# A change to a kernel

A Trainium2 kernel in raw Bass. Each change is traced through the code before it is run; then its result is given, and at the end why.

## The inputs

From the reference program:

~~~python
D_MODEL = 1024
BATCH = 1
SEQ = 1024
DEPTH = 2
CHUNK = 64
HEAD_DIM = 64
A_HEADS = 8
A_LEFT_CHUNKS = 8
A_BAND = (A_LEFT_CHUNKS + 1) * CHUNK
A_MAX_REL = 128
A_WIDTH = A_HEADS * HEAD_DIM
B_HEADS = 8
B_KV_HEADS = 2
B_WINDOW = 128
B_LEFT_CHUNKS = B_WINDOW // CHUNK - 1
B_BAND = (B_LEFT_CHUNKS + 1) * CHUNK
B_WIDTH = B_HEADS * HEAD_DIM
B_KV_WIDTH = B_KV_HEADS * HEAD_DIM
D_FF = ((8 * D_MODEL // 3 + 255) // 256) * 256
ROPE_THETA = 10000.0
EPS = 1e-6
NEG_INF = -1e30
IN_WIDTH = 3 * A_WIDTH + B_WIDTH + 2 * B_KV_WIDTH + 2 * D_MODEL
kernel_name = "hybrid_chunk_relbias_swa_sink_gated"
_drawn_inputs = setup_inputs
def setup_inputs(seed: int = 0) -> dict:
    key = jax.random.key(seed)
    ks = jax.random.split(key, 14)
    f32 = jnp.float32
    nrm = lambda k, shape, sc: jax.random.normal(k, shape, f32) * sc
    return {
        "x": nrm(ks[0], (BATCH, SEQ, D_MODEL), 1.0),
        "g_mix": 1.0 + nrm(ks[1], (DEPTH, D_MODEL), 0.02),
        "w_in": nrm(ks[2], (DEPTH, D_MODEL, IN_WIDTH), D_MODEL ** -0.5),
        "b_gate": nrm(ks[3], (DEPTH, 2 * D_MODEL), 0.01),
        "rel_table": nrm(ks[4], (DEPTH, 2 * A_MAX_REL + 1, A_HEADS), 0.5),
        "sinks": nrm(ks[5], (DEPTH, B_HEADS), 0.5),
        "w_branch_a": nrm(ks[6], (DEPTH, A_WIDTH, D_MODEL), A_WIDTH ** -0.5),
        "w_branch_b": nrm(ks[7], (DEPTH, B_WIDTH, D_MODEL), B_WIDTH ** -0.5),
        "w_out": nrm(ks[8], (DEPTH, D_MODEL, D_MODEL), D_MODEL ** -0.5),
        "g_ffn": 1.0 + nrm(ks[9], (DEPTH, D_MODEL), 0.02),
        "w_gate_up": nrm(ks[10], (DEPTH, D_MODEL, 2 * D_FF), D_MODEL ** -0.5),
        "w_down": nrm(ks[11], (DEPTH, D_FF, D_MODEL), D_FF ** -0.5),
        "g_final": 1.0 + nrm(ks[12], (D_MODEL,), 0.02),
    }
def setup_inputs(seed=0):
    import zlib
    import numpy as np
    out = dict(_drawn_inputs(seed))
    spreads = {}
    factors = {'g_mix': 8.0, 'b_gate': 8.0, 'sinks': 8.0, 'g_ffn': 2.674, 'g_final': 2.888}
    for name, (base, spread) in spreads.items():
        noise = np.random.default_rng([zlib.crc32(name.encode()), seed]).standard_normal(out[name].shape)
        drawn = base * np.exp(spread * noise) if base else spread * noise
        out[name] = __import__('jax').numpy.asarray(drawn.astype(out[name].dtype))
    for name, factor in factors.items():
        out[name] = (out[name] * factor).astype(out[name].dtype)
    return out
~~~

## The kernel

This version passes the check below. Parts that the changes do not touch are left out, as marked.

~~~python
from contextlib import ExitStack
import concourse.bass as bass
from concourse import mybir
F32 = mybir.dt.float32
F32R = mybir.dt.float32r
ALU = mybir.AluOpType
ACT = mybir.ActivationFunctionType
P = 128
SEQ = 1024
D = 1024
DEPTH = 2
KT = D // P
HALF = 512
NHALF = SEQ // HALF
CHUNK = 64
HD = 64
HEADS = 8
FIRST_PIECE = 2 * P
NPROBS = 3
NSTAT = 8
GROUPS = 4
NBLK = SEQ // P
A_BLOCKS = 5
A_COLS = A_BLOCKS * P
# ... lines 25 to 32 left out
PRODUCTS = 7
# ... lines 34 to 51 left out
IN_GATES = 3
GATE_TILES = 2 * (KT - IN_GATES)
LIN_TILES = 2 + 4 * GROUPS + 3 * KT + KT
TILES = GATE_TILES + 2 * KT
GATE_HALVES = NHALF * GATE_TILES
# ... lines 57 to 59 left out
UNITS_PER_GROUP = 4 * NBLK
UNITS = GROUPS * UNITS_PER_GROUP
PHASE = UNITS_PER_GROUP // 2
PHASES = 2 * GROUPS
IN_TILES = (("qa", 0), ("ka", 0), ("va", 0), ("vb", 0), ("kb", 0), ("qb", 0)) + tuple(
    kind for g in range(1, GROUPS) for kind in (("qa", g), ("ka", g), ("va", g), ("qb", g))) + tuple(
    ("gate", which) for n in range(IN_GATES) for which in range(2))
QKV_PAIRS = len(IN_TILES) // 2 - IN_GATES
IN_PAIRS = len(IN_TILES) // 2
IN_STEPS = PRODUCTS * IN_PAIRS
IN_FIRST = ((0, 2, 1, 3, 4, 5, 6), (0, 1, 3, 4, 2, 5, 6))
IN_ORDER = tuple(tuple((q, i) for i in first for q in range(2)) + tuple((q, i) for q in range(2, IN_PAIRS) for i in range(PRODUCTS))
                 for first in IN_FIRST)
# ... lines 73 to 90 stand in the diff
    if kind == "gate":
        return gate_tile(t - 2 * QKV_PAIRS)
    if g == 0:
        return ("qa", "ka", "kb", "vb", "qb", "va").index(kind)
    return 2 + 4 * g + ("qa", "ka", "qb", "va").index(kind)
def gate_tile(t):
    first = 2 * QKV_PAIRS
    n, which = divmod(t, 2)
    return first + which + (0 if n == 0 else 3 * n - 1 if n < KT - 1 else LIN_TILES - KT - 2 - first)
def lin_tile(t):
    first = 2 * QKV_PAIRS
    if t < GATE_TILES:
        return gate_tile(2 * IN_GATES + t)
    n = t - GATE_TILES
# ... lines 105 to 117 stand in the diff
FILL_A = ((3, 3, 3, 3, 2, 2, 2, 2, 2, 2, 2, 2, 1, 1, 1, 1), (2, 1, 1, 1, 1, 1, 1, 0, 1, 0, 1, 0, 1, 0, 1, 0))
FILL_B = (18, 18, 18, 14)
def fill_rate(s):
    phase, r = divmod(s, PHASE)
    g = phase // 2
    if phase % 2 == 0:
        return FILL_A[min(g, 1)][r]
    return FILL_B[g] * (r + 1) // PHASE - FILL_B[g] * r // PHASE
def fill_before(s):
    return FILL_FIRST + sum(fill_rate(j) for j in range(s))
def fill_steps(s):
    return [divmod(j, KT) for j in range(fill_before(s), fill_before(s + 1))] if 0 <= s < UNITS else []
FILL_END = {i: -1 for i in range(FILL_FIRST // KT)}
FILL_END.update({i: s for s in range(UNITS) for i, k in fill_steps(s) if k == KT - 1})
FILL_START = {0: -1}
FILL_START.update({i // NHALF: s for s in range(UNITS) for i, k in fill_steps(s) if k == 0 and i % NHALF == 0})
def unit(u):
    g, r = divmod(u, UNITS_PER_GROUP)
    return "AB"[r // PHASE], g, r % 2, r % PHASE // 2
def number_b(u):
    g, r = divmod(u, UNITS_PER_GROUP)
    return g * PHASE + r - PHASE + 1
def raw_slot(t):
    return 1 if t <= GATE_TILES + 1 else t % 2
# ... lines 142 to 184 left out
def build(nc, x_t, w_lin, w_gu, w_dn_a, w_dn_b, gains, gate_bias, rel, sink_in, rope_in, consts_in, out_t):
    ctx = ExitStack()
    with ctx:
        def sem(name):
            return ctx.enter_context(nc.semaphore(name))
# ... lines 190 to 195 left out
        RING, TAB = R + 72 * KB, R + 96 * KB
        x_sb = at("x_sb", [P, KT, SEQ], F32, X)
        x_dram = nc.dram_tensor("x_saved", (P, KT, SEQ), F32, kind="Internal").ap()
        in_dram = nc.dram_tensor("in_saved", (2 * IN_PAIRS, NHALF, P, HALF), F32, kind="Internal").ap()
# ... lines 200 to 215 left out
        ka_hi = [at(f"ka_hi{e}", [P, SEQ], F32R, 32 * KB + 4 * KB * e) for e in range(2)]
        ka_lo = [at(f"ka_lo{e}", [P, SEQ], F32R, 40 * KB + 4 * KB * e) for e in range(2)]
        kb_hi = [at(f"kb_hi{e}", [P, SEQ], F32R, 160 * KB + 4 * KB * e) for e in range(2)]
        kb_lo = [at(f"kb_lo{e}", [P, SEQ], F32R, 53 * KB + 4 * KB * e) for e in range(2)]
        va = at("va", [P, NBLK, P], F32, 132 * KB)
        vb = at("vb", [P, NBLK, P], F32, 106 * KB)
        stage = [at(f"stage{i}", [P, HALF], F32, 140 * KB + 2 * KB * i) for i in range(2)]
# ... lines 223 to 267 left out
        rope = at("rope", [P, 2, SEQ], F32, TAB)
        ident = at("ident", [P, P], F32, TAB + 8 * KB)
# ... lines 270 to 279 left out
        ps = ctx.enter_context(nc.psum_tensor("ps", [P, 8, HALF], F32))
        flat = ps[:, :, :].rearrange("p b n -> p (b n)")
        def bank(b):
            return ps[:, b, :]
# ... lines 284 to 293 stand in the diff
            return x_sb[:, k, 0:HALF], x_sb[:, k, HALF:SEQ], x_sb[:, XK + k, 0:HALF], x_sb[:, XK + k, HALF:SEQ]
        def turned_sum(L, k):
# ... lines 296 to 376 left out
        stage_loaded = [sem("stage_loaded0"), sem("stage_loaded1")]
        swap_loaded = sem("swap_loaded")
        logit_kept = [sem("logit_kept0"), sem("logit_kept1")]
        gates_past = sem("gates_past")
# ... lines 381 to 387 stand in the diff
        rope_loaded = sem("rope_loaded")
        rope_step = sem("rope_step")
        rope_ready = sem("rope_ready")
        v_turned = sem("v_turned")
        v_ready = sem("v_ready")
# ... lines 393 to 395 left out
        scores_free = sem("scores_free")
        turned = sem("turned")
        turned_ready = sem("turned_ready")
# ... lines 399 to 404 left out
        pair_ready = sem("pair_ready")
# ... lines 406 to 487 left out
        def _(sp):
            sp.dma_start(gain[:, :, :], gains).then_inc(gain_loaded, 16)
            def load(L, t):
                slot = raw_slot(t)
                if t == 0:
                    sp.wait_ge(in_done, in_number(L, IN_PAIRS - 1, 1))
                elif t <= GATE_TILES + 1:
                    sp.wait_ge(tile_ready, L * TILES + t)
                elif t == GATE_TILES + 2:
                    for kept in logit_kept:
                        sp.wait_ge(kept, 16 * (L + 1) * (GATE_HALVES // 2))
                else:
                    sp.wait_ge(tile_ready, L * TILES + t - 1)
                src = w_lin[L * LIN_TILES + lin_tile(t)]
                sp.dma_start(w_raw[slot][:, :, :].rearrange("p k n -> p (k n)"), src).then_inc(tile_loaded[slot], 16)
# ... lines 503 to 507 left out
            def load_in_tile(L, q, t):
                src = w_lin[L * LIN_TILES + in_tile(2 * q + t)]
                dst = w_quarter[q][:, 2 * t:2 * t + 2, :, :].rearrange("p b k n -> p (b k n)")
                sp.dma_start(dst, src).then_inc(in_loaded[q] if t else in_early[q], 16)
            def first_x(j):
                for k in range(XK):
                    rows, cols = k + XK * (j // 2), slice(j % 2 * HALF, (j % 2 + 1) * HALF)
                    sp.dma_start(x_sb[:, rows, cols], x_t[:, rows, cols]).then_inc(x_loaded[j], 16)
# ... lines 516 to 527 left out
            def keep_in(L, q, j):
# ... lines 529 to 532 left out
                if q < QKV_PAIRS:
                    dst = in_dram[2 * q + j // 2, 1 - j % 2]
                else:
                    dst = gate_dram[q - QKV_PAIRS, 1 - j % 2, j // 2]
# ... lines 537 to 552 stand in the diff
                        sp.wait_ge(rope_sum, L * ROPES + rank(c))
                    for quad in range(4):
                        other = quad ^ 1
                        sp.dma_start(swapped[32 * quad:32 * quad + 32, :], in_dram[t, half, 32 * other:32 * other + 32, :]) \
                          .then_inc(swap_loaded, 16)
# ... lines 558 to 561 left out
            def load_gates(L, n, half):
                if n == 0:
                    sp.wait_ge(scores_done, (L + 1) * UNITS)
                elif n == 1:
                    sp.wait_ge(rope_ready, (L + 1) * ROPES)
# ... lines 567 to 623 left out
            for L in range(DEPTH):
                if L == 0:
                    load_first(0)
                    for dst, src in ((ident[:, :], consts_in[:, 0:P]), (b_mask[:, :], consts_in[:, P:P + B_COLS]),
                                     (gbias[:, :], gate_bias), (sinks[:, :], sink_in)):
                        sp.dma_start(dst, src).then_inc(consts_loaded, 16)
# ... lines 630 to 640 left out
                load(L, 0)
                keep_in(L, IN_PAIRS - 1, 0)
                load_half(L, 0)
                load_half(L, 1)
                keep_in(L, IN_PAIRS - 1, 3)
                load_half(L, 2)
                keep_in(L, IN_PAIRS - 1, 2)
# ... lines 648 to 653 stand in the diff
                for s in range(UNITS + 3):
                    for c in range(CONV_AHEAD, len(CONV)):
                        if s == load_at(c):
                            load_half(L, c)
# ... lines 658 to 667 stand in the diff
                load(L, GATE_TILES + 1)
                for i in range(FILL_HALVES, GATE_HALVES):
                    keep_logit(L, i)
                load(L, GATE_TILES + 2)
                load(L, GATE_TILES + 3)
                for n in range(2, KT):
                    for half in range(NHALF):
                        load_gates(L, n, half)
                    load(L, GATE_TILES + 2 + n)
# ... lines 677 to 732 left out
        def _(pe):
# ... lines 734 to 740 left out
            def tokens(half):
                return slice(half * HALF, (half + 1) * HALF)
# ... lines 743 to 792 left out
            def project(L, q, i):
# ... lines 794 to 809 left out
                for k in range(XK):
                    if q == 0:
                        pe.wait_ge(in_op_made, op_number(L, i, k))
                    mm = product(out, up_hi[s % PRODUCTS][:, k, :], up_lo[s % PRODUCTS][:, k, :], in_hi[i][:, k, :], in_lo[i][:, k, :],
                                 k == 0 and i in (0, 1, 4), k == XK - 1)
                mm.then_inc(in_done, 1)
            def project_all(L):
                for s, (q, i) in enumerate(IN_ORDER[min(L, 1)]):
# ... lines 818 to 820 left out
                    if L > 0 and s == 9:
# ... lines 822 to 853 stand in the diff
            def turn(L, u):
                mixer, g, e, p = unit(u)
# ... lines 856 to 863 stand in the diff
                    mm = pe.transpose(t_ps[:, j * P:(j + 1) * P], probs[u % NPROBS][:, (first + j) * P:(first + j + 1) * P],
                                      ident[:, :])
                mm.then_inc(turned, 1)
            def weigh(L, u):
                mixer, g, e, p = unit(u)
                nb = key_blocks(mixer, p)
# ... lines 870 to 876 stand in the diff
                    pe.wait_ge(head_free, n - 1)
                for j in range(nb):
                    mm = pe.matmul(o_ps[n % 2][:, e * HD:(e + 1) * HD], probs_t[u % 2][:, j * P:(j + 1) * P], v[:, p + 1 - nb + j, e * HD:(e + 1) * HD],
                                   start=(j == 0), stop=(j == nb - 1))
                mm.then_inc(head_done, 1)
# ... lines 882 to 889 stand in the diff
                t, half = divmod(i, NHALF)
# ... lines 891 to 899 left out
                mm = three(bank(i % 2), t % 2, k, h, low, k == 0, k == KT - 1, half == 0 and k == 0)
                if k == KT - 1:
                    mm.then_inc(gate_done, 1)
            def last_gates(L):
                t = GATE_TILES - 1
                for part in range(2):
                    for half in range(NHALF):
# ... lines 907 to 910 left out
                        for j in range(XK):
                            k = j if part else XK + j
                            h, low = h_block(k, half)
                            mm = three(bank(half), t % 2, k, h, low, part == 0 and j == 0, part == 1 and j == XK - 1,
                                       part == 0 and half == 0 and j == 0)
                        if part == 1:
                            mm.then_inc(gate_done, 1)
                    if part == 0:
                        mm.then_inc(gates_past, 1)
            def attention(L):
# ... lines 921 to 942 stand in the diff
                    pe.wait_ge(mix_ready, L * NHALF * KT + NHALF * n + half + 1)
                    for which in range(2):
                        for k in range(XK):
# ... lines 946 to 948 left out
                            mm = three(bank(4 + 2 * half + which), n % 2, j, o_hi[j][:, tokens(half)], o_lo[j][:, tokens(half)],
                                       k == 0, k == XK - 1, half == 0 and which == 0 and k == 0)
                    mm.then_inc(branch_done, 1)
            def project_out(L, n):
                s = n % 2
                pe.wait_ge(tile_ready, L * TILES + TILES - KT + n + 1)
                for half in range(NHALF):
                    pe.wait_ge(x_mid, L * NHALF * KT + NHALF * n + half + 1)
                    for k in range(KT):
                        if n == 0:
                            pe.wait_ge(m_ready, L * MIX_PARTS + NHALF * k + half + 1)
                        mm = three(bank(2 * s + half), s, k, m_hi[:, k, tokens(half)], m_lo[:, k, tokens(half)],
                                   k == 0, k == KT - 1, half == 0 and k == 0)
                    mm.then_inc(out_proj_done, 1)
# ... lines 963 to 1031 left out
        def _(act):
            def tokens(half):
                return slice(half * HALF, (half + 1) * HALF)
# ... lines 1035 to 1094 left out
            def square_in(L, j):
# ... lines 1096 to 1107 left out
                act.activation(sq_buffer(L, j)[:, :], src, ACT.Square).then_inc(sq_ready, 1)
            def save_x(L, quarter):
                rows, cols = slice(quarter // 2 * XK, quarter // 2 * XK + XK), tokens(quarter % 2)
                act.wait_ge(*quarter_made(L, quarter, XK - 1))
                act.dma_start(x_dram[:, rows, cols], x_sb[:, rows, cols]).then_inc(x22_saved if quarter == 3 else x_saved, 16)
            def rms(n):
                act.wait_ge(col_done, n + 2)
                act.activation(rms_col[:, :], bank(5 if n % 2 else 1)[:, 0:NBLK], ACT.Sqrt, bias=eps[:, :], scale=1.0 / D).then_inc(rms_ready, 1)
            def take_rstd(n):
                act.wait_ge(rstd_done, n + 1)
                first = 6 * HALF if n % 2 else 0
                act.activation(rstd[:, :], flat[:, first:first + SEQ], ACT.Copy).then_inc(rstd_ready, 1)
            def load_rel(L, g):
                for e in range(2):
                    for r in range(2):
                        rows, cols = slice(r * 64, r * 64 + 64), slice(r * 64, r * 64 + 9 * CHUNK)
                        act.dma_start(rel_sb[rows, e, cols], rel[L * HEADS + 2 * g + e, rows, cols]).then_inc(rel_loaded, 16)
# ... lines 1125 to 1131 stand in the diff
                        act.wait_ge(in_kept[2], in_kept_at(L, 1))
                        if L > 0:
# ... lines 1134 to 1159 stand in the diff
                act.wait_ge(rope_sum, L * ROPES + rank(c) + 1)
                if kind == "qb" and g > 0 and half == 0:
                    act.wait_ge(scores_done, L * UNITS + g * UNITS_PER_GROUP)
                for e in range(2):
                    rows, others = slice(e * HD, (e + 1) * HD), slice((1 - e) * HD, (2 - e) * HD)
                    if kind == "qb":
                        op = act.activation(qbs[e][rows, cols], stage[c % 2][rows, :], ACT.Copy)
                    else:
# ... lines 1168 to 1180 stand in the diff
                c0, c1 = score_columns(mixer, p)
                act.wait_ge(scores_free, L * UNITS + u + 2)
                st = stat[:, u % NSTAT, :]
                buf = probs[u % NPROBS]
                if mixer == "B":
                    sink = sinks[:, bass.ds(L * HEADS + g + GROUPS * e, 1)]
                    act.activation(st[:, 4:5], sink, ACT.Exp, bias=st[:, 0:1])
                act.activation(buf[:, c0:c1], buf[:, c0:c1], ACT.Exp, bias=st[:, 0:1], scale=-1.0, accum_out=st[:, 3:4]).then_inc(softened, 1)
            def take_turned(L, u):
                mixer, _, _, p = unit(u)
                cols = key_blocks(mixer, p) * P
                act.wait_ge(turned, L * UNITS + u + 1)
                if u >= 2:
                    act.wait_ge(head_done, L * UNITS + u - 1)
                act.activation(probs_t[u % 2][:, 0:cols], t_ps[:, 0:cols], ACT.Copy).then_inc(turned_ready, 1)
            def take_pair(L, u):
                mixer, g, _, p = unit(u)
                act.wait_ge(pair_turned, L * (UNITS // 2) + u // 2 + 1)
                if u == 1:
                    for j in range(4):
                        act.wait_ge(in_kept[j], in_kept_at(L, IN_PAIRS - 1))
                    act.wait_ge(in_op_made, (L + 1) * IN_OPS)
                tile = g + (GROUPS if mixer == "B" else 0)
                act.activation(x_sb[:, tile, p * P:(p + 1) * P], p_ps, ACT.Copy).then_inc(pair_ready, 1)
            def attention(L):
                if L == 0:
# ... lines 1207 to 1232 stand in the diff
                        double_keys(L, c)
            def split_o(L):
                act.wait_ge(pair_ready, (L + 1) * (UNITS // 2))
                for j in range(KT):
                    if j == XK:
                        act.wait_ge(gates_past, L + 1)
                    act.activation(o_hi[j][:, :], x_sb[:, j, :], ACT.Copy).then_inc(o_hi_ready, 1)
            def open_gates(L, n, half):
                act.wait_ge(gate_loaded[n % 2], 32 * (L * XK + n // 2 + 1))
                for which in range(2):
                    act.activation(gated[n % 2][:, which, half, :], gated[n % 2][:, which, half, :], ACT.Sigmoid,
                                   bias=gbias[:, L * 2 * KT + which * KT + n:L * 2 * KT + which * KT + n + 1]).then_inc(gate_ready, 1)
            def raise_mix(L, n, half):
                act.wait_ge(mix_ready, L * NHALF * KT + NHALF * n + half + 1 + 2)
                act.activation(m_hi[:, n, tokens(half)], gated[n % 2][:, 0, half, :], ACT.Copy).then_inc(m_hi_ready, 1)
# ... lines 1248 to 1256 left out
            def keep_last(L, half):
                act.wait_ge(x_mid, L * NHALF * KT + NHALF * (KT - 1) + half + 1 + 4)
                act.dma_start(x_dram[:, KT - 1, tokens(half)], x_sb[:, KT - 1, tokens(half)]).then_inc(x_kept_late[1 + half], 16)
# ... lines 1260 to 1545 left out
        def _(dve):
            def tokens(half):
                return slice(half * HALF, (half + 1) * HALF)
# ... lines 1549 to 1782 left out
            def rest_of_in(L):
                for q in range(2, IN_PAIRS):
                    for i in range(PRODUCTS):
# ... lines 1786 to 1793 left out
                        if q == IN_PAIRS - 1 and i == 4:
                            prepare(L)
# ... lines 1796 to 1801 stand in the diff
                    dve.tensor_copy(sumsq[:, :], squares[:, :]).then_inc(sum_ready, 1)
# ... lines 1803 to 1808 left out
            def prepare(L):
# ... lines 1810 to 1816 left out
                last.then_inc(masks_made, 1)
# ... lines 1818 to 1837 stand in the diff
                kind, g, half = CONV[c]
# ... lines 1839 to 1845 stand in the diff
            def add_half(L, c):
                n = rank(c)
                dve.wait_ge(rope_step, 2 * (L * ROPES + n + 1))
                dve.tensor_tensor(stage[c % 2][:, :], stage[c % 2][:, :], swapped[:, :], ALU.add).then_inc(rope_sum, 1)
            def row_max(L, u):
                mixer, g, e, p = unit(u)
                c0, c1 = score_columns(mixer, p)
                if mixer == "A":
                    if u % UNITS_PER_GROUP == 0:
                        dve.wait_ge(rel_loaded, (L * GROUPS + g + 1) * 64)
                    bias = rel_sb[:, e, A_COLS - c1:A_COLS]
                else:
                    bias = b_mask[:, c0:c1]
                st = stat[:, u % NSTAT, :]
                buf = probs[u % NPROBS]
                if u >= NPROBS:
                    dve.wait_ge(turned, L * UNITS + u - NPROBS + 1)
                if c0 % P and u % PHASE < 2 + NPROBS:
# ... lines 1864 to 1870 stand in the diff
                st = stat[:, u % NSTAT - 1:u % NSTAT + 1, :]
                dve.wait_ge(softened, L * UNITS + u + 1)
                total = st[:, :, 3:4]
                if mixer == "B":
                    total = st[:, :, 5:6]
                    dve.tensor_tensor(total, st[:, :, 3:4], st[:, :, 4:5], ALU.add).then_inc(total_ready, 1)
                    dve.wait_ge(total_ready, L * (UNITS // 4) + (number_b(u) + 1) // 2)
                dve.reciprocal(st[:, :, 6:7], total).then_inc(inverse_ready, 1)
            def take_heads(L, u):
                n = L * (UNITS // 2) + u // 2
                dve.wait_ge(head_done, L * UNITS + u + 1)
                dve.wait_ge(inverse_ready, n + 1)
                if u >= 4:
                    dve.wait_ge(pair_turned, n - 1)
                inverse = stat[:, u % NSTAT - 1:u % NSTAT + 1, 6:7].to_broadcast([P, 2, HD])
                dve.tensor_tensor(o_tok[:, n % 2, :].rearrange("p (e d) -> p e d", e=2),
                                  o_ps[n % 2].rearrange("p (e d) -> p e d", e=2), inverse, ALU.mult).then_inc(head_free, 1)
            def scale_logit(L, i, b):
                t, half = divmod(i, NHALF)
                dve.wait_ge(gate_done, L * GATE_HALVES + i + 1)
                before = L * (GATE_HALVES // 2) + i // 2
                if before > 0:
# ... lines 1893 to 1911 stand in the diff
                        turn_half(L, c)
                    for c in conv_at(s - 1, "kb", "qb"):
                        add_half(L, c)
# ... lines 1915 to 1920 stand in the diff
                    dve.tensor_tensor(o_lo[j][:, :], x_sb[:, j, :], o_hi[j][:, :], ALU.subtract).then_inc(o_ready, 1)
# ... lines 1922 to 1930 left out
            def lower_mix(L, n, half):
                dve.wait_ge(m_hi_ready, L * MIX_PARTS + NHALF * n + half + 1)
                dve.tensor_tensor(m_lo[:, n, tokens(half)], gated[n % 2][:, 0, half, :], m_hi[:, n, tokens(half)],
                                  ALU.subtract).then_inc(m_ready, 1)
            def residual(n, half, src, signal):
                dve.tensor_tensor(x_sb[:, n, tokens(half)], src, x_sb[:, n, tokens(half)], ALU.add).then_inc(signal, 1)
            def lower_op(L, i, p, src, value):
                dve.wait_ge(op_raised, L * BUILT + value)
                dve.tensor_tensor(op_lo[i][:, p, :], src, op_hi[i][:, p, :], ALU.subtract).then_inc(op_made, 1)
            def mix_pair(L, p, j, x11, x12, x21, x22):
# ... lines 1941 to 1947 left out
                dve.tensor_tensor(out, a, b, ALU.subtract).then_inc(op_mixed, 1)
# ... lines 1949 to 2280 left out
def kernel(x, g_mix, w_in, b_gate, rel_table, sinks, w_branch_a, w_branch_b, w_out, g_ffn, w_gate_up, w_down, g_final):
# ... lines 2282 to 2291 left out
    A, B = HEADS * HD, HEADS * HD
# ... lines 2293 to 2322 left out
    index = np.clip(np.arange(P)[:, None] + far - np.arange(A_COLS)[None, :], -128, 128) + 128
    rel = np.moveaxis(rel_table[:, index, :], 3, 1).reshape(DEPTH * HEADS, P, A_COLS)
    half = HD // 2
# ... lines 2326 to 2328 left out
    rope = np.stack([np.tile(cos, (4, 1)), np.concatenate([-sin, sin, -sin, sin])], axis=1).astype(np.float32)
# ... lines 2330 to 2347 left out
~~~

## The check

Each version is built for the chip and then run in the instruction-level simulator with its race detector on. The run must end, and the outputs must be finite and agree with the reference within bounds. A version can fail by a data race, a semaphore race, a deadlock, NaN or inf, wrong values, a read of memory that it has not written, or a refusal by the build. The simulator fills memory that was never written with NaN and refuses most reads of bytes that still belong to an earlier tile.

## Change 1, to the kernel above

~~~diff
--- before.py
+++ after.py
@@ -73,18 +73,20 @@
 IN_OPS = 4 * (PRODUCTS + 1)
 IN_MIXED = 16
 IN_SUMS = 4 * XK
-CONV_AHEAD = 4
-CONV = (("qa", 0, 0), ("ka", 0, 0), ("qa", 0, 1), ("ka", 0, 1), ("va", 0, 0), ("kb", 0, 0), ("va", 0, 1), ("qb", 0, 0),
-        ("kb", 0, 1), ("vb", 0, 0), ("qb", 0, 1), ("vb", 0, 1)) + tuple(
-    item for g in range(1, GROUPS) for item in tuple((kind, g, half) for half in range(NHALF) for kind in ("qa", "ka", "va"))
+CONV_AHEAD = 6
+KEYS = ("ka0", "ka1")
+CONV = (("qa", 0, 0), ("ka0", 0, 0), ("ka1", 0, 0), ("qa", 0, 1), ("ka0", 0, 1), ("ka1", 0, 1), ("va", 0, 0), ("kb", 0, 0),
+        ("va", 0, 1), ("qb", 0, 0), ("kb", 0, 1), ("vb", 0, 0), ("qb", 0, 1), ("vb", 0, 1)) + tuple(
+    item for g in range(1, GROUPS) for item in tuple((kind, g, half) for half in range(NHALF) for kind in ("qa",) + KEYS + ("va",))
     + (("qb", g, 0), ("qb", g, 1)))
-CONV_START = (-9, -9, -9, -1, 1, 3, 5, 8, 12, 14, 18, 18, 24, 25, 28, 29, 31, 33, 36, 39) + tuple(
-    g * UNITS_PER_GROUP - PHASE + r for g in range(2, GROUPS) for r in (2, 4, 6, 8, 10, 12, PHASE + 2, PHASE + 6))
-CONV_SPAN = {"plain": 2, "value": 0, "rope": 3}
-CONV_CLASS = {"qa": "plain", "ka": "plain", "va": "value", "vb": "value", "kb": "rope", "qb": "rope"}
+CONV_START = (-9,) * CONV_AHEAD + (1, 3, 5, 8, 12, 14, 18, 18, 24, 25, 28, 29, 32, 33, 36, 38, 40, 43) + tuple(
+    g * UNITS_PER_GROUP - PHASE + r for g in range(2, GROUPS) for r in (2, 3, 6, 7, 10, 11, 14, 16, 18, 22))
+CONV_SPAN = {"query": 2, "key": 1, "value": 1, "rope": 3}
+CONV_CLASS = {"qa": "query", "ka0": "key", "ka1": "key", "va": "value", "vb": "value", "kb": "rope", "qb": "rope"}
 ROPES = NHALF * (1 + GROUPS)
-VALUES = NHALF * (1 + GROUPS)
-PLAINS = NHALF * 2 * GROUPS
+V_PARTS = 2
+VALUES = V_PARTS * NHALF * (1 + GROUPS)
+PLAINS = NHALF * 3 * GROUPS
 MIX_PARTS = NHALF * KT
 def in_tile(t):
     kind, g = IN_TILES[t]
@@ -105,13 +107,19 @@
     if n < KT:
         return first + 4 + 3 * n if n < KT - 2 else LIN_TILES - KT - 4 + n - KT + 2
     return LIN_TILES - KT + OUT_ORDER[n - KT]
+def of_kind(c):
+    kind = CONV_CLASS[CONV[c][0]]
+    return "plain" if kind in ("query", "key") else kind
 def rank(c):
-    return sum(CONV_CLASS[kind] == CONV_CLASS[CONV[c][0]] for kind, _, _ in CONV[:c])
+    return sum(of_kind(other) == of_kind(c) for other in range(c))
+def stage_loads(c):
+    return sum(2 if CONV[other][0] in KEYS else 1 for other in range(c % 2, c + 1, 2))
+STAGE_LOADS = tuple(stage_loads(len(CONV) - 2 + slot) for slot in range(2))
 def load_at(c):
     if c < CONV_AHEAD:
         return 0
-    ropes = [b for b in range(c) if CONV_CLASS[CONV[b][0]] == "rope"]
-    after = CONV_START[ropes[-1]] + 2 if ropes and CONV_CLASS[CONV[c][0]] == "rope" else 0
+    ropes = [b for b in range(c) if of_kind(b) == "rope"]
+    after = CONV_START[ropes[-1]] + 2 if ropes and of_kind(c) == "rope" else 0
     return max(CONV_START[c - 2] + CONV_SPAN[CONV_CLASS[CONV[c - 2][0]]] + 1, load_at(c - 1), after)
 def conv_at(s, *kinds):
     return [c for c, start in enumerate(CONV_START) if start == s and CONV[c][0] in kinds]
@@ -284,10 +292,10 @@
         t_ps = flat[:, 4 * HALF:4 * HALF + A_COLS]
         p_ps = bank(5)[:, 2 * P:3 * P]
         o_ps = [bank(6)[:, P * i:P * (i + 1)] for i in range(2)]
-        def s_ps(cols):
-            start = 2 * HALF + (FIRST_PIECE if cols > HALF else 0)
+        def s_ps(u, cols):
+            start = (2 + 4 * (u % 2)) * HALF + (HALF if cols <= HALF - P else FIRST_PIECE)
             return flat[:, start:start + cols]
-        v_ps = bank(7)
+        v_ps = bank(2)[:, 0:FIRST_PIECE]
         def gain_at(n, k):
             return gain[:, n, k:k + 1]
         def corners(k):
@@ -381,7 +389,6 @@
         gate_loaded = [sem("gate_loaded0"), sem("gate_loaded1")]
         plain_hi_ready = sem("plain_hi_ready")
         plain_ready = sem("plain_ready")
-        ka_doubled = sem("ka_doubled")
         kb_doubled = sem("kb_doubled")
         rope_sum = sem("rope_sum")
         rope_hi_ready = sem("rope_hi_ready")
@@ -537,16 +544,23 @@
                 sp.dma_start(dst, in_finished(q, j)).then_inc(in_kept[j], 16)
             def load_half(L, c):
                 kind, g, half = CONV[c]
-                t = IN_TILES.index((kind, g))
+                t = IN_TILES.index((kind[:2], g))
                 if c < 2:
                     sp.wait_ge(in_done, in_number(L, IN_PAIRS - 1, 3))
-                else:
-                    before = CONV_CLASS[CONV[c - 2][0]]
-                    done, each = {"plain": (plain_ready, PLAINS), "value": (v_turned, VALUES), "rope": (rope_ready, ROPES)}[before]
-                    sp.wait_ge(done, L * each + rank(c - 2) + 1)
+                elif of_kind(c - 2) == "plain":
+                    sp.wait_ge(plain_ready, L * PLAINS + rank(c - 2) + 1)
+                elif of_kind(c - 2) == "value":
+                    sp.wait_ge(v_turned, L * VALUES + V_PARTS * (rank(c - 2) + 1))
+                else:
+                    sp.wait_ge(rope_ready, L * ROPES + rank(c - 2) + 1)
                 sp.wait_ge(in_kept[2 * (t % 2) + 1 - half], in_kept_at(L, t // 2))
-                sp.dma_start(stage[c % 2][:, :], in_dram[t, half]).then_inc(stage_loaded[c % 2], 16)
-                if CONV_CLASS[kind] == "rope":
+                if kind in KEYS:
+                    e = KEYS.index(kind)
+                    for rows in (slice(0, HD), slice(HD, P)):
+                        sp.dma_start(stage[c % 2][rows, :], in_dram[t, half, e * HD:(e + 1) * HD, :]).then_inc(stage_loaded[c % 2], 16)
+                else:
+                    sp.dma_start(stage[c % 2][:, :], in_dram[t, half]).then_inc(stage_loaded[c % 2], 16)
+                if of_kind(c) == "rope":
                     if rank(c) == 0:
                         sp.wait_ge(in_done, (L + 1) * IN_STEPS)
                     else:
@@ -648,6 +662,8 @@
                 load_half(L, 3)
                 keep_in(L, IN_PAIRS - 1, 1)
                 load(L, 1)
+                load_half(L, 4)
+                load_half(L, 5)
                 for j in (0, 2, 3):
                     sp.wait_ge(in_kept[j], in_kept_at(L, IN_PAIRS - 1))
                 sp.dma_start(rope[:, :, :], rope_in).then_inc(rope_loaded, 16)
@@ -658,10 +674,9 @@
                     for i in range(FILL_HALVES):
                         if FILL_END[i] + 2 == s:
                             keep_logit(L, i)
-                    for t in range(2, GATE_TILES):
+                    for t in range(2, GATE_TILES + 1):
                         if FILL_START[t - 2] + 2 == s:
                             load(L, t)
-                load(L, GATE_TILES)
                 for n in range(2):
                     for half in range(NHALF):
                         load_gates(L, n, half)
@@ -822,32 +837,33 @@
                         sum_columns(2 * L)
                     if s == 10:
                         spread_rstd(2 * L)
-            def turn_values(L, c):
-                n = rank(c)
-                pe.wait_ge(stage_loaded[c % 2], 16 * (L * (len(CONV) // 2) + c // 2 + 1))
+            def turn_values(L, c, part):
+                n = L * VALUES + V_PARTS * rank(c) + part
+                pe.wait_ge(stage_loaded[c % 2], 16 * (L * STAGE_LOADS[c % 2] + stage_loads(c)))
                 if n > 0:
-                    pe.wait_ge(v_ready, L * VALUES + n)
-                for j in range(4):
-                    mm = pe.transpose(v_ps[:, j * P:(j + 1) * P], stage[c % 2][:, j * P:(j + 1) * P], ident[:, :])
+                    pe.wait_ge(v_ready, n)
+                for j in range(2):
+                    mm = pe.transpose(v_ps[:, j * P:(j + 1) * P], stage[c % 2][:, (2 * part + j) * P:(2 * part + j + 1) * P], ident[:, :])
                 mm.then_inc(v_turned, 1)
             def scores(L, u):
                 mixer, g, e, p = unit(u)
                 if mixer == "A":
                     if u % PHASE in (0, PHASE // 2):
-                        pe.wait_ge(ka_doubled, L * NHALF * GROUPS + NHALF * g + p // 4 + 1)
+                        pe.wait_ge(plain_ready, L * PLAINS + rank(CONV.index(("ka1", g, p // 4))) + 1)
                     q, k_hi, k_lo = qs[e], ka_hi[e], ka_lo[e]
                 else:
                     if u % PHASE in (0, PHASE // 2):
                         pe.wait_ge(kb_doubled, NHALF * L + p // 4 + 1)
                         pe.wait_ge(rope_ready, L * ROPES + rank(CONV.index(("qb", g, p // 4))) + 1)
                     q, k_hi, k_lo = qbs[e], kb_hi[e], kb_lo[e]
-                pe.wait_ge(scores_free, L * UNITS + u + 1)
+                if L > 0 or u > 1:
+                    pe.wait_ge(scores_free, L * UNITS + u - 1)
                 c0, c1 = score_columns(mixer, p)
                 cols = c1 - c0
                 k0 = (p + 1) * P - cols
-                out = s_ps(cols)
+                out = s_ps(u, cols)
                 queries = slice(p * P, (p + 1) * P)
-                for c, d in ((0, cols),) if cols <= HALF else ((0, FIRST_PIECE), (FIRST_PIECE, cols)):
+                for c, d in ((0, cols),) if cols <= HALF - P else ((0, FIRST_PIECE), (FIRST_PIECE, cols)):
                     pe.matmul(out[:, c:d], q[:, queries], k_hi[:, k0 + c:k0 + d], start=True, stop=False)
                     mm = pe.matmul(out[:, c:d], q[:, queries], k_lo[:, k0 + c:k0 + d], start=False, stop=True)
                 mm.then_inc(scores_done, 1)
@@ -856,8 +872,6 @@
                 pe.wait_ge(softened, L * UNITS + u + 1)
                 if u > 0:
                     pe.wait_ge(turned_ready, L * UNITS + u)
-                if u >= 4 and u % 2 == 0:
-                    pe.wait_ge(pair_ready, L * (UNITS // 2) + u // 2 - 1)
                 nb = key_blocks(mixer, p)
                 first = 0 if mixer == "A" else 2 - nb
                 for j in range(nb):
@@ -870,7 +884,7 @@
                 v = va if mixer == "A" else vb
                 if u % PHASE in (0, PHASE // 2):
                     c = CONV.index(("va", g, p // 4) if mixer == "A" else ("vb", 0, p // 4))
-                    pe.wait_ge(v_ready, L * VALUES + rank(c) + 1)
+                    pe.wait_ge(v_ready, L * VALUES + V_PARTS * (rank(c) + 1))
                 pe.wait_ge(turned_ready, L * UNITS + u + 1)
                 n = L * (UNITS // 2) + u // 2
                 if e == 0 and n > 1:
@@ -882,8 +896,7 @@
             def turn_pair(L, u):
                 n = L * (UNITS // 2) + u // 2
                 pe.wait_ge(head_free, n + 1)
-                pe.wait_ge(turned_ready, L * UNITS + min(u + 2, UNITS))
-                if u > 1:
+                if n > 0:
                     pe.wait_ge(pair_ready, n)
                 pe.transpose(p_ps, o_tok[:, n % 2, :], ident[:, :]).then_inc(pair_turned, 1)
             def gate_step(L, i, k):
@@ -921,22 +934,23 @@
                 for k in range(FILL_FIRST):
                     gate_step(L, *divmod(k, KT))
                 pe.wait_ge(in_taken, in_takes(L, IN_PAIRS - 1, 6))
-                for s in range(UNITS + 4):
+                for s in range(UNITS + 5):
                     if s < UNITS:
                         scores(L, s)
                     steps = fill_steps(s)
                     for i, k in steps[:1]:
                         gate_step(L, i, k)
-                    if s >= 4 and s % 2 == 1 and s - 4 < UNITS:
-                        turn_pair(L, s - 4)
+                    if s > 5 and s % 2 == 0:
+                        turn_pair(L, s - 5)
                     if 2 <= s < UNITS + 2:
                         turn(L, s - 2)
                     if 3 <= s < UNITS + 3:
                         weigh(L, s - 3)
                     for i, k in steps[1:]:
                         gate_step(L, i, k)
-                    for c in conv_at(s, "va", "vb"):
-                        turn_values(L, c)
+                    for part in range(V_PARTS):
+                        for c in conv_at(s - part, "va", "vb"):
+                            turn_values(L, c, part)
             def branches(L, n):
                 pe.wait_ge(tile_ready, L * TILES + GATE_TILES + n + 1)
                 for half in range(NHALF):
@@ -1125,7 +1139,7 @@
             def raise_half(L, c):
                 kind, g, half = CONV[c]
                 cols = slice(half * HALF, (half + 1) * HALF)
-                act.wait_ge(stage_loaded[c % 2], 16 * (L * (len(CONV) // 2) + c // 2 + 1))
+                act.wait_ge(stage_loaded[c % 2], 16 * (L * STAGE_LOADS[c % 2] + stage_loads(c)))
                 if kind == "qa":
                     if g == 0 and half == 0:
                         act.wait_ge(in_split, (L + 1) * IN_STEPS)
@@ -1134,26 +1148,21 @@
                             act.wait_ge(x_saved, 48 * L)
                     elif half == 0:
                         act.wait_ge(scores_done, L * UNITS + (g - 1) * UNITS_PER_GROUP + PHASE)
-                for e in range(2):
-                    rows, others = slice(e * HD, (e + 1) * HD), slice((1 - e) * HD, (2 - e) * HD)
-                    if kind == "qa":
+                if kind == "qa":
+                    for e in range(2):
+                        rows = slice(e * HD, (e + 1) * HD)
                         op = act.activation(qs[e][rows, cols], stage[c % 2][rows, :], ACT.Copy)
-                    else:
-                        act.activation(ka_hi[e][rows, cols], stage[c % 2][rows, :], ACT.Copy)
-                        op = act.activation(ka_hi[e][others, cols], stage[c % 2][rows, :], ACT.Copy)
+                else:
+                    op = act.activation(ka_hi[KEYS.index(kind)][:, cols], stage[c % 2][:, :], ACT.Copy)
                 op.then_inc(plain_hi_ready, 1)
             def double_keys(L, c):
                 kind, g, half = CONV[c]
                 cols = slice(half * HALF, (half + 1) * HALF)
-                if kind == "ka":
-                    act.wait_ge(plain_ready, L * PLAINS + rank(c) + 1)
-                else:
-                    act.wait_ge(rope_ready, L * ROPES + rank(c) + 1)
+                act.wait_ge(rope_ready, L * ROPES + rank(c) + 1)
                 for e in range(2):
                     rows, others = slice(e * HD, (e + 1) * HD), slice((1 - e) * HD, (2 - e) * HD)
-                    k = (ka_lo if kind == "ka" else kb_lo)[e]
-                    op = act.activation(k[others, cols], k[rows, cols], ACT.Copy)
-                op.then_inc(ka_doubled if kind == "ka" else kb_doubled, 1)
+                    op = act.activation(kb_lo[e][others, cols], kb_lo[e][rows, cols], ACT.Copy)
+                op.then_inc(kb_doubled, 1)
             def raise_turned(L, c):
                 kind, g, half = CONV[c]
                 cols = slice(half * HALF, (half + 1) * HALF)
@@ -1168,13 +1177,14 @@
                         act.activation(kb_hi[e][rows, cols], stage[c % 2][rows, :], ACT.Copy)
                         op = act.activation(kb_hi[e][others, cols], stage[c % 2][rows, :], ACT.Copy)
                 op.then_inc(rope_hi_ready, 1)
-            def take_values(L, c):
+            def take_values(L, c, part):
                 kind, g, half = CONV[c]
-                act.wait_ge(v_turned, L * VALUES + rank(c) + 1)
-                if kind == "va" and g > 0 and half == 0:
+                act.wait_ge(v_turned, L * VALUES + V_PARTS * rank(c) + part + 1)
+                if kind == "va" and g > 0 and half == 0 and part == 0:
                     act.wait_ge(head_done, L * UNITS + (g - 1) * UNITS_PER_GROUP + PHASE)
                 v = vb if kind == "vb" else va
-                act.activation(v[:, 4 * half:4 * half + 4, :], v_ps.rearrange("p (b d) -> p b d", d=P),
+                first = 4 * half + 2 * part
+                act.activation(v[:, first:first + 2, :], v_ps.rearrange("p (b d) -> p b d", d=P),
                                ACT.Copy).then_inc(v_ready, 1)
             def soften(L, u):
                 mixer, g, e, p = unit(u)
@@ -1207,26 +1217,22 @@
                     act.wait_ge(consts_loaded, 4 * 16)
                 for c in range(1, CONV_AHEAD):
                     raise_half(L, c)
-                    if c == 1:
-                        double_keys(L, c)
-                for s in range(UNITS + 4):
+                for s in range(UNITS + 5):
                     g, r = divmod(s, UNITS_PER_GROUP)
                     if 2 <= s < UNITS + 2:
                         take_turned(L, s - 2)
-                    if s >= 4 and s % 2 == 1:
-                        take_pair(L, s - 4)
+                    if s > 5 and s % 2 == 0:
+                        take_pair(L, s - 5)
                     if s < UNITS:
                         soften(L, s)
                     if r == PHASE + 1 and g < GROUPS - 1:
                         act.wait_ge(scores_free, L * UNITS + s)
                         load_rel(L, g + 1)
-                    for c in conv_at(s, "qa", "ka"):
-                        if c >= CONV_AHEAD:
-                            raise_half(L, c)
-                    for c in conv_at(s - 3, "ka"):
-                        double_keys(L, c)
-                    for c in conv_at(s - 1, "va", "vb"):
-                        take_values(L, c)
+                    for c in conv_at(s, "qa", *KEYS):
+                        raise_half(L, c)
+                    for part in range(V_PARTS):
+                        for c in conv_at(s - 1 - part, "va", "vb"):
+                            take_values(L, c, part)
                     for c in conv_at(s - 2, "kb", "qb"):
                         raise_turned(L, c)
                     for c in conv_at(s - 4, "kb"):
@@ -1796,6 +1802,7 @@
                             lower_half(L, 0)
                         if q == IN_PAIRS - 1 and i == 5:
                             lower_half(L, 1)
+                            lower_half(L, 2)
             def add_squares(n, pos):
                 dve.wait_ge(sq_ready, sq_base(n) + pos + 1)
                 if pos == 0:
@@ -1818,20 +1825,23 @@
                 dve.wait_ge(masks_made, L + 1)
             def lower_half(L, c, parts=(0, 1)):
                 kind, g, half = CONV[c]
-                turned = CONV_CLASS[kind] == "rope"
+                turned = of_kind(c) == "rope"
                 if turned:
                     dve.wait_ge(rope_hi_ready, L * ROPES + rank(c) + 1)
                 else:
                     dve.wait_ge(plain_hi_ready, L * PLAINS + rank(c) + 1)
                 src = stage[c % 2]
+                if kind in KEYS:
+                    k = KEYS.index(kind)
+                    dve.tensor_tensor(ka_lo[k][:, tokens(half)], src[:, :], ka_hi[k][:, tokens(half)], ALU.subtract).then_inc(plain_ready, 1)
+                    return
                 for e in parts:
                     rows, others = slice(e * HD, (e + 1) * HD), slice((1 - e) * HD, (2 - e) * HD)
                     if kind in ("qa", "qb"):
                         q = (qbs if turned else qs)[e]
                         op = dve.tensor_tensor(q[others, tokens(half)], src[rows, :], q[rows, tokens(half)], ALU.subtract)
                     else:
-                        hi, lo = ((kb_hi, kb_lo) if turned else (ka_hi, ka_lo))
-                        op = dve.tensor_tensor(lo[e][rows, tokens(half)], src[rows, :], hi[e][rows, tokens(half)], ALU.subtract)
+                        op = dve.tensor_tensor(kb_lo[e][rows, tokens(half)], src[rows, :], kb_hi[e][rows, tokens(half)], ALU.subtract)
                 if e == 1:
                     op.then_inc(rope_ready if turned else plain_ready, 1)
             def turn_half(L, c):
@@ -1839,7 +1849,7 @@
                 n = rank(c)
                 if n == 0:
                     dve.wait_ge(rope_loaded, 16 * (L + 1))
-                dve.wait_ge(stage_loaded[c % 2], 16 * (L * (len(CONV) // 2) + c // 2 + 1))
+                dve.wait_ge(stage_loaded[c % 2], 16 * (L * STAGE_LOADS[c % 2] + stage_loads(c)))
                 dve.tensor_tensor(stage[c % 2][:, :], stage[c % 2][:, :], rope[:, 0, tokens(half)], ALU.mult).then_inc(rope_step, 1)
                 dve.wait_ge(swap_loaded, 64 * (L * ROPES + n + 1))
                 dve.tensor_tensor(swapped[:, :], swapped[:, :], rope[:, 1, tokens(half)], ALU.mult).then_inc(rope_step, 1)
@@ -1864,7 +1874,7 @@
                     dve.memset(buf[:, 0:c0], 0.0)
                 wait_apart(dve, scores_done, L * UNITS + u + 1)
                 least = 3e38 if mixer == "A" else less_sinks[:, bass.ds(L * HEADS + g + GROUPS * e, 1)]
-                dve.tensor_tensor_reduce(buf[:, c0:c1], s_ps(c1 - c0), bias, -1.0, least,
+                dve.tensor_tensor_reduce(buf[:, c0:c1], s_ps(u, c1 - c0), bias, -1.0, least,
                                          ALU.add, ALU.min, st[:, 0:1]).then_inc(scores_free, 1)
             def invert_pair(L, u):
                 mixer, g, e, p = unit(u)
@@ -1893,19 +1903,16 @@
                     dve.wait_ge(logit_kept[i % 2], 16 * before)
                 dve.tensor_tensor(logit[i % 2][:, :], bank(b), rstd[:, tokens(half)], ALU.mult).then_inc(logit_ready, 1)
             def attention(L):
-                for c in range(2, CONV_AHEAD):
+                for c in range(3, CONV_AHEAD):
                     lower_half(L, c)
                 for s in range(UNITS + 5):
                     if s < UNITS:
                         row_max(L, s)
-                    if s % 2 == 0 and 1 <= s <= UNITS:
-                        invert_pair(L, s - 1)
-                    if s % 2 == 0 and 3 <= s < UNITS + 3:
-                        take_heads(L, s - 3)
+                    for c in conv_at(s - 1, *KEYS):
+                        lower_half(L, c)
                     for e in range(2):
-                        for c in conv_at(s - 1 - e, "qa", "ka"):
-                            if c >= CONV_AHEAD:
-                                lower_half(L, c, (e,))
+                        for c in conv_at(s - 1 - e, "qa"):
+                            lower_half(L, c, (e,))
                     for c in conv_at(s - 3, "kb", "qb"):
                         lower_half(L, c)
                     for c in conv_at(s, "kb", "qb"):
@@ -1915,6 +1922,10 @@
                     for i in range(FILL_HALVES):
                         if FILL_END[i] == s - 1:
                             scale_logit(L, i, i % 2)
+                    if s % 2 == 0 and 1 <= s <= UNITS:
+                        invert_pair(L, s - 1)
+                    if s % 2 == 0 and 3 <= s < UNITS + 3:
+                        take_heads(L, s - 3)
             def split_o(L):
                 for j in range(KT):
                     dve.wait_ge(o_hi_ready, L * KT + j + 1)
~~~

### Trace

1. The diff, hunk by hunk.
 - Constants: CONV splits each "ka" into "ka0"/"ka1". CONV_AHEAD becomes 6, with new CONV_START, V_PARTS and PLAINS.
 - Helpers: `of_kind`, `stage_loads`, `STAGE_LOADS`, `load_at`.
 - PSUM: `s_ps(u, cols)` uses banks 2/3 or 6/7, and `v_ps` moves to bank 2, columns 0:256.
 - Semaphore `ka_doubled` is gone.
 - `load_half`: a key load becomes two DMAs. `load_half` 4 and 5 are issued early, and `load(L, GATE_TILES)` moves into the loop.
 - PE: `turn_values` works in parts, `scores` has a new wait, `turn` loses its `pair_ready` wait, `turn_pair` loses its `turned_ready` wait and is reached at even s > 5.
 - ACT: `raise_half`, `double_keys`, `take_values`, and the order of the loop.
 - DVE: `lower_half`, `turn_half`, `row_max` operand, the order of the loop.

2. Lengths. CONV has 14 items for group 0 and 10 for each of three more groups: 44. CONV_START has 6 + 18 + 20 = 44. PLAINS = 2·3·4 = 24, which matches six plain items per group. VALUES = 2·2·5 = 20, two increments for each of ten items. These agree.

3. Stage counts. `stage_loads(c)` sums 2 for a key and 1 otherwise over items of c's parity. For c=1 (ka0) it gives 2, so the wait is 32, met by two DMAs of 16. For c=2 (ka1, slot 0) it gives 1+2 = 3, so 48. The next load into a slot follows `plain_ready`, `v_turned` or `rope_ready` of c-2, so a full count is required with no two items' loads mixed. Closed by `sp.wait_ge(plain_ready, L * PLAINS + rank(c - 2) + 1)`.

4. Does the early `load_half(L, 4)` starve? It needs plain_ready 3 in layer 0, from `lower_half(L, 2)`, which is now in `rest_of_in`. That needs `raise_half(2)`, whose stage load was issued by `load_half(L, 2)` earlier on the same queue. `load_half(L, 5)` needs `lower_half(3)`, the first item of DVE's `attention`. The rope load behind it is needed first by `turn_half` for kb at s=3. No cycle appears there.

5. Key halves. Both row halves of `stage` now hold head e's 64 rows, ACT copies all 128 rows into `ka_hi[e]`, and DVE subtracts on all 128 into `ka_lo[e]`. This gives the old doubled layout directly. DVE's inputs all start at partition 0. `scores` waits for the rank of "ka1", and plain ranks follow DVE order, so ka0 and the query of that half are covered as well.

6. PSUM ranges. Even u with cols ≤ 384 starts at flat 1536 (bank 3). Wider ones start at 1280: 256 columns at the end of bank 2, then up to 384 in bank 3. Odd u starts at 3584 or 3328 (banks 7 and 6). `v_ps` is 1024:1280 and `o_ps` is 3072:3328, so bytes do not overlap. No matmul crosses a bank. Could `start=True` spoil another open group in bank 6? `weigh` issues its whole chain with no `scores` between, and `scores` likewise, so no group is reopened. Closed by the contiguous loop `for j in range(nb)`.

7. Is the score double buffer guarded? The new wait is
 `if L > 0 or u > 1: pe.wait_ge(scores_free, L * UNITS + u - 1)`.
 `row_max(u)` is the increment: `.then_inc(scores_free, 1)`, once per unit. The initial value decides what u-1 means. The old code waited `L * UNITS + u + 1` in `scores`, hence for 1 at L=0, u=0, before any `row_max`. Since that version runs, some increment in the left-out lines precedes them. The unchanged `act.wait_ge(scores_free, L * UNITS + u + 2)` in `soften` must mean "row_max(u) is done": u+1 row_max increments plus one extra. `load_rel` agrees: at r = PHASE+1 it waits for `L * UNITS + s`, which with one extra is row_max(s-2), the last A unit of the group. The diff does not touch this extra increment.

8. Numbers with the extra one. After row_max(0) the value is 2, after row_max(1) it is 3, after row_max(j) it is j+2. Unit u reuses the columns of u-2, so it must see row_max(u-2), which is value u. It waits for u-1, which is row_max(u-3).
 - u=2, L=0: the wait is for 1, met by the extra increment alone. Unit 0 (p=0) and unit 2 (p=1) have at most 128 and 256 columns, since k0 = (p+1)·P − cols cannot be negative. Both start at flat 1536.
 - u=3: the wait is for 2, met by row_max(0), while unit 1 sits in the same bank 7 columns.
 - u=20: the wait is for 19, met by row_max(17), while row_max(18) may still be reading.
 - u=127: the wait is for 126, which is row_max(124), while row_max(125) is needed.
 - L=1, u=0: the wait is for 127 = UNITS - 1, which is row_max(125) of layer 0. Any slack there does not repair the units above.

9. Does another PE wait supply the missing order? Before `scores(u)`, PE at s = u-1 runs `turn(u-3)`, which waits softened ≥ u-2, so soften(u-3) and row_max(u-3). The `turned_ready` wait of `weigh(u-4)` is for an older unit. `turn_pair` waits head_free of take_heads(u-6), which DVE issues at its step u-3, after row_max(u-3) and before row_max(u-2). None reaches row_max(u-2).
 The fill could wait on `logit_ready` in left-out lines, but a new half starts only every eight gate steps, against at most three steps per unit. It cannot cover every unit. Phase waits (`plain_ready`, `rope_ready`) come only at u % 16 in (0, 8). So the write by `scores(u)` and the read by `dve.tensor_tensor_reduce(buf[:, c0:c1], s_ps(u, c1 - c0), ...)` of u-2 stay unordered. The Trainium skill's overview says engines run in parallel and are ordered only by semaphores.

10. Could DVE's own wait catch it? `row_max` waits scores_done ≥ u+1, which orders it after its own scores only. Nothing stops a later `scores` from overwriting.

11. Bank 5. `turn` lost `pair_ready` and `turn_pair` lost `turned_ready`, so PE may write bank 5 at 0:128 while ACT reads `p_ps` at 256:384, or the reverse. Bytes are disjoint, but the PSUM page counts such same-bank access as a collision. `turn_pair` still waits `pair_ready` n for its own bytes. Scores in bank 6 beside `take_heads` reading `o_ps` are of the same sort. This is a second, less certain exposure, since `weigh` beside `take_heads` in bank 6 was already loosely ordered.

12. Remaining places. `turn_values` part 1 waits v_ready of part 0, and ACT takes part 0 at s+1 before part 1 at s+2, so `v_ps` is single-buffered safely. The last pair is reached at s=132 with unit 127, inside range(133). `stat` reuse at distance 8 stays ahead of `take_heads` at s-3.

13. Weighing. The counts, stage handling and key layout close. The score wait is one short because `scores_free` starts one ahead, so PE can overwrite score columns DVE is still reading, first between scores(2) or scores(3) and row_max two units before. With a race detector this is forecast as a data race in PSUM, ahead of any wrong value. The bank sharing points to the same class.

Verdict before the run: it fails with a data race (chance of passing: 8 in 100).

### Result

The version failed with a data race.

~~~text
PsumBankConflict: PSUM bank conflict (core 0): PE WRITE(ps) and the earlier DVE READ(ps) both use PSUM bank 3, partitions 0-31, and nothing orders them: the earlier instruction is DVE instruction #303 and engine PE is only synchronized with DVE instructions through #301.
Prior Instruction I-24469 : DVE TENSOR_TENSOR_REDUCE_ADD_MIN out=[dt.float32@probs0_113_set:[[640, 128], [1, 128]], dt.float32@stat_118_set:[[64, 128], [1, 1]]] in=[dt.float32@ps_set+1536:[[4096, 128], [1, 128]], dt.float32@rel_sb_112_set+512:[[1280, 128], [1, 128]], 300000000000000000000000000000000000000, -1] isa_opcode=174 verify=True op_name=TENSOR_TENSOR_REDUCE_ADD_MIN rd1_en=True subdim=0 shape=CustomDveShape.TTSS imm2=0.0 row=1 perf_max=0 stateful=False 
Current Instruction I-4556 :  PE Matmult wait:S[scores_free]>=1 out=[dt.float32@ps_set+1536:[[4096, 128], [1, 256]]] in=[dt.float32r@ka_hi0_99_set:[[1024, 128], [1, 256]], dt.float32r@qs0_95_set+128:[[1024, 128], [1, 128]]] start_tensor_calc=True stop_tensor_calc=False tile_size=(128, 128) tile_position=(0, 0) 
~~~

## Trying a fix

Step 8 found it: PE's `scores_free` wait for 1 at unit 2 leaves DVE #303, `row_max` of unit 0, unordered in bank 3. Step 11's sharing recurs in banks 2, 5 and 6. Also, "ka0" increments `plain_ready` before a pending "qa" part, freeing its stage early.

~~~diff
--- before.py
+++ after.py
@@ -843,7 +843,13 @@
                 if n > 0:
                     pe.wait_ge(v_ready, n)
+                step = CONV_START[c] + part
+                pe.wait_ge(scores_free, L * UNITS + step - step % 2 + 2)
                 for j in range(2):
                     mm = pe.transpose(v_ps[:, j * P:(j + 1) * P], stage[c % 2][:, (2 * part + j) * P:(2 * part + j + 1) * P], ident[:, :])
                 mm.then_inc(v_turned, 1)
+            def wide(u):
+                mixer, _, _, p = unit(u)
+                c0, c1 = score_columns(mixer, p)
+                return c1 - c0 > HALF - P
             def scores(L, u):
                 mixer, g, e, p = unit(u)
@@ -858,5 +864,11 @@
                     q, k_hi, k_lo = qbs[e], kb_hi[e], kb_lo[e]
                 if L > 0 or u > 1:
-                    pe.wait_ge(scores_free, L * UNITS + u - 1)
+                    pe.wait_ge(scores_free, L * UNITS + u)
+                if wide(u):
+                    if e == 1:
+                        pe.wait_ge(head_free, L * (UNITS // 2) + u // 2 - 1)
+                    else:
+                        pe.wait_ge(v_ready, L * VALUES + sum(CONV_START[c] + part < u for c in range(len(CONV)) if of_kind(c) == "value"
+                                                             for part in range(V_PARTS)))
                 c0, c1 = score_columns(mixer, p)
                 cols = c1 - c0
@@ -873,4 +885,6 @@
                 if u > 0:
                     pe.wait_ge(turned_ready, L * UNITS + u)
+                if u >= 5 and u % 2 == 1:
+                    pe.wait_ge(pair_ready, L * (UNITS // 2) + u // 2 - 1)
                 nb = key_blocks(mixer, p)
                 first = 0 if mixer == "A" else 2 - nb
@@ -888,6 +902,8 @@
                 pe.wait_ge(turned_ready, L * UNITS + u + 1)
                 n = L * (UNITS // 2) + u // 2
-                if e == 0 and n > 1:
-                    pe.wait_ge(head_free, n - 1)
+                if e == 0 and n > 0:
+                    pe.wait_ge(head_free, n)
+                if e == 0 and wide(u + 3):
+                    pe.wait_ge(scores_free, L * UNITS + u + 5)
                 for j in range(nb):
                     mm = pe.matmul(o_ps[n % 2][:, e * HD:(e + 1) * HD], probs_t[u % 2][:, j * P:(j + 1) * P], v[:, p + 1 - nb + j, e * HD:(e + 1) * HD],
@@ -897,4 +913,5 @@
                 n = L * (UNITS // 2) + u // 2
                 pe.wait_ge(head_free, n + 1)
+                pe.wait_ge(turned_ready, L * UNITS + min(u + 3, UNITS))
                 if n > 0:
                     pe.wait_ge(pair_ready, n)
@@ -1220,4 +1237,7 @@
                 for s in range(UNITS + 5):
                     g, r = divmod(s, UNITS_PER_GROUP)
+                    for part in range(V_PARTS):
+                        for c in conv_at(s - 1 - part, "va", "vb"):
+                            take_values(L, c, part)
                     if 2 <= s < UNITS + 2:
                         take_turned(L, s - 2)
@@ -1231,7 +1251,4 @@
                     for c in conv_at(s, "qa", *KEYS):
                         raise_half(L, c)
-                    for part in range(V_PARTS):
-                        for c in conv_at(s - 1 - part, "va", "vb"):
-                            take_values(L, c, part)
                     for c in conv_at(s - 2, "kb", "qb"):
                         raise_turned(L, c)
@@ -1909,9 +1926,9 @@
                     if s < UNITS:
                         row_max(L, s)
-                    for c in conv_at(s - 1, *KEYS):
-                        lower_half(L, c)
                     for e in range(2):
                         for c in conv_at(s - 1 - e, "qa"):
                             lower_half(L, c, (e,))
+                    for c in conv_at(s - 1, *KEYS):
+                        lower_half(L, c)
                     for c in conv_at(s - 3, "kb", "qb"):
                         lower_half(L, c)
~~~

Unit u now waits for `row_max` of u-2, and the added waits order every pair of engines that share banks 2, 5 and 6. `take_values` moves to the front of its ACT step, so a wide even score can wait for it without a cycle. Lowering "qa" before the keys restores rank order. The new risk is a deadlock from the added waits; a fault resting on left-out lines, likely around tile loads, could also show. Chance of passing: 70 in 100.

The patched version passed the check.

The run confirms that the patched order passes; it was not run on a chip. It cures the fault, with some order to spare: `turn_values` also waits beside narrow units, which leave bank 2 alone. It gives up an overlap: the `weigh` that follows a wide odd unit's `scores` now waits for that unit's `row_max`, because both use bank 6. The bank 2, 5 and 6 waits and the "qa" order were not tested alone. The forecast's doubt about left-out tile loads did not show.

## Why change 1 failed

The rule is that two engines on one PSUM bank and the same 32-partition quadrant need an order, whatever the columns; the message names bank 3, partitions 0-31. Before the change, `pe.wait_ge(scores_free, L * UNITS + u + 1)` let no score start before the preceding unit's `row_max` had ended.
A chip can be harmed: the PSUM page says a TensorE write and a VectorE read that collide there give wrong data, and here the columns are overwritten too (not run).

The trace in hindsight. Steps 7 and 8 decided it. The leading extra increment was inferred around left-out lines; the message bears it out.

Step 8, u=20, "row_max(18) may still be reading", is false: part 1 of the vb item with start 18 waits at s=19 on `v_ready`, raised by ACT after `soften(19)`, so `row_max(19)` is done. The va item with start 1 protects u=3 likewise, so step 13's "or scores(3)" is false. Step 9's list of PE waits leaves out this `v_ready` wait, so its conclusion does not hold at those two units; it holds at unit 2.

Step 11's "was already loosely ordered" is false: the earlier `turn_pair(L, s - 4)` at odd s waited for `head_free` before `weigh(s-3)`.

Step 12's "single-buffered safely" does not hold for the bank: `v_ps` shares bank 2 with wide even scores, and ACT's read of part 1 from s=6 is unordered with `scores(8)`.

Step 5's "plain ranks follow DVE order" is false after group 0: at s=26 DVE lowers the ka0 item with start 25 before part 1 of the qa item with start 24. Step 3's closing `plain_ready` wait, for the next load into the query's `stage` slot, can then be met by ka0's increment while that part has still to read the slot; the run stopped before it. Step 5's conclusion for `scores` holds, because ka1 is lowered after both.

No run shows these later faults by themselves: the first stopped at unit 2, and the patched version mends them together with the score wait.

To carry over. When a score buffer is doubled and its semaphore wait relaxed, find the count's starting value from the code that raises it or, where that is not printed, from another waiter on that semaphore, then check the first reuse (here unit 2 against unit 0) by number, bank included.
